# SSD decay differences recast as split float32r matmuls with a shared triangular stationary operand, plus reordering of PE and VectorE work in the group window

A Trainium2 kernel in raw Bass, reviewed for correctness before it was run.

## The reference

~~~python
import jax, jax.numpy as jnp
from jax import lax
import numpy as np
D_MODEL = 2048
BATCH = 1
SEQ = 256
DEPTH = 1
D_MIX = 2 * D_MODEL
D_A = D_MIX // 2
CHUNK_A = 128
N_GROUPS_A = 16
D_HEAD_A = D_A // N_GROUPS_A
D_SSM = D_MIX - D_A
SSM_HEAD_DIM = 64
N_SSM_HEADS = D_SSM // SSM_HEAD_DIM
N_SSM_GROUPS = 8
HEADS_PER_GROUP = N_SSM_HEADS // N_SSM_GROUPS
D_STATE = 128
SSM_CONV = 4
SSD_CHUNK = 128
D_XBC = D_SSM + 2 * N_SSM_GROUPS * D_STATE
D_IN = 2 * D_A + D_SSM + D_XBC + N_SSM_HEADS
D_FF = 5632
FFN_CONV = 3
D_PLE = 256
EPS = 1e-6
kernel_name = "hybrid_gmlp_ssd_convffn_ple"
def rms_norm(x, g):
    xf = x.astype(jnp.float32)
    y = xf * lax.rsqrt(jnp.mean(xf * xf, axis=-1, keepdims=True) + EPS)
    return (y * g.astype(jnp.float32)).astype(x.dtype)
def causal_dwconv(x, w, b):
    k_w = w.shape[0]
    s = x.shape[1]
    xp = jnp.pad(x, ((0, 0), (k_w - 1, 0), (0, 0)))
    y = b
    for k in range(k_w):
        y = y + xp[:, k:k + s] * w[k]
    return y
def gmlp_chunk_mixer(uv, ln_g, ln_b, w_s, b_s):
    bn, s, _ = uv.shape
    uv = jax.nn.gelu(uv)
    u, v = jnp.split(uv, 2, axis=-1)
    v = v.reshape(bn, s // CHUNK_A, CHUNK_A, N_GROUPS_A, D_HEAD_A)
    vf = v.astype(jnp.float32)
    mu = jnp.mean(vf, axis=-1, keepdims=True)
    var = jnp.mean(jnp.square(vf - mu), axis=-1, keepdims=True)
    g = ln_g.reshape(N_GROUPS_A, D_HEAD_A).astype(jnp.float32)
    bb = ln_b.reshape(N_GROUPS_A, D_HEAD_A).astype(jnp.float32)
    vn = ((vf - mu) * lax.rsqrt(var + EPS) * g + bb).astype(uv.dtype)
    mask = jnp.tril(jnp.ones((CHUNK_A, CHUNK_A), dtype=bool))
    ws = jnp.where(mask[None], w_s, jnp.zeros_like(w_s))
    sg = jnp.einsum('gts,bcsgd->bctgd', ws, vn) + b_s.T[:, :, None]
    return u * sg.reshape(bn, s, D_A)
def ssd_chunked(xs, dt, a, bm, cm, d_skip):
    bn, s, _ = xs.shape
    nc = s // SSD_CHUNK
    shp = (bn, nc, SSD_CHUNK, N_SSM_GROUPS, HEADS_PER_GROUP)
    x5 = xs.reshape(shp + (SSM_HEAD_DIM,))
    dt5 = dt.reshape(shp)
    b5 = bm.reshape(bn, nc, SSD_CHUNK, N_SSM_GROUPS, D_STATE)
    c5 = cm.reshape(bn, nc, SSD_CHUNK, N_SSM_GROUPS, D_STATE)
    a_dt = dt5 * a.reshape(N_SSM_GROUPS, HEADS_PER_GROUP)
    x_dt = x5 * dt5[..., None]
    a_cs = jnp.cumsum(a_dt, axis=2)
    a_t = jnp.moveaxis(a_cs, 2, -1)
    diff = a_t[..., :, None] - a_t[..., None, :]
    mask = jnp.tril(jnp.ones((SSD_CHUNK, SSD_CHUNK), dtype=bool))
    l_mat = jnp.exp(jnp.where(mask, diff, -jnp.inf))
    scores = jnp.einsum('bclgn,bcsgn->bcgls', c5, b5)
    y_diag = jnp.einsum('bcgrls,bcsgrp->bclgrp', scores[:, :, :, None] * l_mat, x_dt)
    decay_states = jnp.exp(a_cs[:, :, -1:] - a_cs)
    states = jnp.einsum('bclgn,bclgrp->bcgrpn', b5, x_dt * decay_states[..., None])
    chunk_decay = jnp.exp(a_cs[:, :, -1])
    def step(h, inp):
        dec, st = inp
        return dec[..., None, None] * h + st, h
    h0 = jnp.zeros((bn, N_SSM_GROUPS, HEADS_PER_GROUP, SSM_HEAD_DIM, D_STATE), jnp.float32)
    _, h_in = lax.scan(step, h0, (jnp.moveaxis(chunk_decay, 1, 0), jnp.moveaxis(states, 1, 0)))
    h_in = jnp.moveaxis(h_in, 0, 1)
    y_off = jnp.einsum('bclgn,bcgrpn->bclgrp', c5, h_in) * jnp.exp(a_cs)[..., None]
    y = y_diag + y_off + d_skip.reshape(N_SSM_GROUPS, HEADS_PER_GROUP, 1) * x5
    return y.reshape(bn, s, D_SSM)
def mamba2_mixer(z, xbc, dt_raw, conv_w, conv_b, dt_bias, a_log, d_skip, norm_g):
    bn, s, _ = z.shape
    xbc = jax.nn.silu(causal_dwconv(xbc, conv_w, conv_b))
    n_bc = N_SSM_GROUPS * D_STATE
    xs = xbc[..., :D_SSM].astype(jnp.float32)
    bm = xbc[..., D_SSM:D_SSM + n_bc].astype(jnp.float32)
    cm = xbc[..., D_SSM + n_bc:].astype(jnp.float32)
    dt = jax.nn.softplus(dt_raw.astype(jnp.float32) + dt_bias.astype(jnp.float32))
    a = -jnp.exp(a_log.astype(jnp.float32))
    y = ssd_chunked(xs, dt, a, bm, cm, d_skip.astype(jnp.float32))
    y = y * jax.nn.silu(z.astype(jnp.float32))
    yg = y.reshape(bn, s, N_SSM_GROUPS, D_SSM // N_SSM_GROUPS)
    yg = yg * lax.rsqrt(jnp.mean(yg * yg, axis=-1, keepdims=True) + EPS)
    y = yg.reshape(bn, s, D_SSM) * norm_g.astype(jnp.float32)
    return y.astype(z.dtype)
def setup_inputs(seed: int = 0) -> dict:
    key = jax.random.key(seed)
    ks = jax.random.split(key, 32)
    f32 = jnp.float32
    nrm = lambda k, shape, scale: jax.random.normal(k, shape, f32) * scale
    gain = lambda k, n: 1.0 + 0.05 * jax.random.normal(k, (DEPTH, n), f32)
    dt0 = jnp.exp(jax.random.uniform(ks[5], (DEPTH, N_SSM_HEADS), f32,
                                     np.log(1e-3).astype(np.float32), np.log(1e-1).astype(np.float32)))
    dt_bias = dt0 + jnp.log(-jnp.expm1(-dt0))
    return {
        "x": jax.random.normal(ks[0], (BATCH, SEQ, D_MODEL), f32),
        "p": jax.random.normal(ks[1], (DEPTH, BATCH, SEQ, D_PLE), f32),
        "norm_mix_g": gain(ks[2], D_MODEL),
        "w_in": nrm(ks[3], (DEPTH, D_MODEL, D_IN), D_MODEL ** -0.5),
        "ln_a_g": gain(ks[4], D_A),
        "ln_a_b": nrm(ks[6], (DEPTH, D_A), 0.02),
        "w_s": nrm(ks[7], (DEPTH, N_GROUPS_A, CHUNK_A, CHUNK_A), CHUNK_A ** -0.5),
        "b_s": 1.0 + nrm(ks[8], (DEPTH, N_GROUPS_A, CHUNK_A), 0.1),
        "norm_a_g": gain(ks[9], D_A),
        "conv_ssm_w": nrm(ks[10], (DEPTH, SSM_CONV, D_XBC), SSM_CONV ** -0.5),
        "conv_ssm_b": nrm(ks[11], (DEPTH, D_XBC), 0.02),
        "dt_bias": dt_bias,
        "a_log": jnp.log(jax.random.uniform(ks[12], (DEPTH, N_SSM_HEADS), f32, 1.0, 16.0)),
        "d_skip": 1.0 + nrm(ks[13], (DEPTH, N_SSM_HEADS), 0.1),
        "ssm_norm_g": gain(ks[14], D_SSM),
        "w_out": nrm(ks[15], (DEPTH, D_MIX, D_MODEL), D_MIX ** -0.5),
        "norm_ffn_g": gain(ks[16], D_MODEL),
        "w_up": nrm(ks[17], (DEPTH, D_MODEL, 2 * D_FF), D_MODEL ** -0.5),
        "conv_ffn_w": nrm(ks[18], (DEPTH, FFN_CONV, 2 * D_FF), FFN_CONV ** -0.5),
        "conv_ffn_b": nrm(ks[19], (DEPTH, 2 * D_FF), 0.02),
        "w_down": nrm(ks[20], (DEPTH, D_FF, D_MODEL), D_FF ** -0.5),
        "norm_ple_g": gain(ks[21], D_MODEL),
        "w_ple_gate": nrm(ks[22], (DEPTH, D_MODEL, D_MODEL), D_MODEL ** -0.5),
        "w_ple": nrm(ks[23], (DEPTH, D_PLE, D_MODEL), D_PLE ** -0.5),
        "norm_final_g": 1.0 + 0.05 * jax.random.normal(ks[24], (D_MODEL,), f32),
    }
def reference(x, p, norm_mix_g, w_in, ln_a_g, ln_a_b, w_s, b_s, norm_a_g,
              conv_ssm_w, conv_ssm_b, dt_bias, a_log, d_skip, ssm_norm_g, w_out,
              norm_ffn_g, w_up, conv_ffn_w, conv_ffn_b, w_down,
              norm_ple_g, w_ple_gate, w_ple, norm_final_g):
    h = x
    o_z = 2 * D_A
    o_xbc = o_z + D_SSM
    o_dt = o_xbc + D_XBC
    for i in range(DEPTH):
        a = rms_norm(h, norm_mix_g[i])
        proj = a @ w_in[i]
        y_a = gmlp_chunk_mixer(proj[..., :o_z], ln_a_g[i], ln_a_b[i], w_s[i], b_s[i])
        y_a = rms_norm(y_a, norm_a_g[i])
        y_b = mamba2_mixer(proj[..., o_z:o_xbc], proj[..., o_xbc:o_dt], proj[..., o_dt:],
                           conv_ssm_w[i], conv_ssm_b[i], dt_bias[i], a_log[i], d_skip[i],
                           ssm_norm_g[i])
        h = h + jnp.concatenate([y_a, y_b], axis=-1) @ w_out[i]
        f = rms_norm(h, norm_ffn_g[i])
        hid = causal_dwconv(f @ w_up[i], conv_ffn_w[i], conv_ffn_b[i])
        gate, up = jnp.split(hid, 2, axis=-1)
        h = h + (jax.nn.silu(gate) * up) @ w_down[i]
        g_ple = jax.nn.sigmoid(rms_norm(h, norm_ple_g[i]) @ w_ple_gate[i])
        h = h + g_ple * (p[i] @ w_ple[i])
    return rms_norm(h, norm_final_g)
_drawn_inputs = setup_inputs
def setup_inputs(seed=0):
    import zlib
    import numpy as np
    out = dict(_drawn_inputs(seed))
    spreads = {}
    factors = {'ln_a_g': 4.049,
     'ln_a_b': 22.097,
     'conv_ssm_b': 4.062,
     'conv_ffn_b': 5.389,
     'norm_ple_g': 8.0}
    for name, (base, spread) in spreads.items():
        noise = np.random.default_rng([zlib.crc32(name.encode()), seed]).standard_normal(out[name].shape)
        drawn = base * np.exp(spread * noise) if base else spread * noise
        out[name] = __import__('jax').numpy.asarray(drawn.astype(out[name].dtype))
    for name, factor in factors.items():
        out[name] = (out[name] * factor).astype(out[name].dtype)
    return out
~~~

## The kernel before

This version passed the check below.

Parts that the change does not touch are left out, as marked.

~~~python
from contextlib import ExitStack
import concourse.bass as bass
from concourse import mybir
F32 = mybir.dt.float32
F32R = mybir.dt.float32r
ALU = mybir.AluOpType
ACT = mybir.ActivationFunctionType
AX = mybir.AxisListType
P = 128
SEQ = 256
NT = SEQ // P
D = 2048
KD = D // P
NB = 512
NBLK = D // NB
BT = NB // P
GROUPS = 8
HPG = 4
HD = 64
GC = HPG * HD
HEADS = GROUPS * HPG
D_FF = 5632
KF = D_FF // P
FB = D_FF // NB
D_PLE = 256
EPS = 1e-6
KC = 2
SLOTS = 4
CB = KD // KC
CF = KF // KC
# ... lines 31 to 35 left out
CHUNK_D = (F0 + 2 * FB) * CB
CHUNK_P = CHUNK_D + NBLK * CF
CHUNK_E = CHUNK_P + NBLK
CHUNKS = CHUNK_E + NBLK * CB
AHEAD = 12
A_Z, A_VU, A_P, A_E = 0, 4, 12, 16
V_G, V_O, V_F, V_D = 0, 8, 16, 38
C_MIX, C_FFN, C_PLE, C_A, C_SSM, C_BS = 0, 16, 32, 48, 64, 80
C_CONV = 96
C_CONVF = C_CONV + GROUPS * BT * 5
N_PRM = C_CONVF + 2 * KF * 4
class Order:
    def __init__(self, sem):
        self.sem, self.n, self.i, self.per = sem, 0, 0, 0
    def mark(self, instruction):
        instruction.then_inc(self.sem, 1)
        self.n += 1
    def wait(self, engine):
        engine.wait_ge(self.sem, self.per * self.i + self.n)
    def enter(self, i, per, first=0):
# ... lines 56 to 61 left out
def build(nc, x, xT, wstream, wdt, prm_d, rows_d, wsT_d, ln_d, pT_d, gf_d, out):
    ctx = ExitStack()
    with ctx:
        def sb(stack, name, shape, dt=F32):
            return stack.enter_context(nc.sbuf_tensor(name, shape, dt))
        def sem(name):
            return ctx.enter_context(nc.semaphore(name))
# ... lines 69 to 95 left out
        ssG, rG = cols(2), cols(2)
        mv, rs, nm = cols(16, 8, 2), cols(8), cols(8)
        bst = cols(48, 8, 6)
        z4 = h[:, :].rearrange("p (g t c) -> p g t c", g=GROUPS, t=NT)
        v = h[:, 0:1024].rearrange("p (t c) -> p t c", t=NT)
        u = h[:, 1024:2048].rearrange("p (t c) -> p t c", t=NT)
        wsT = h[:, 2048:2560].rearrange("p (g t) -> p g t", g=BT)
        lnr = h[:, 2560:3584].rearrange("p (a c) -> p a c", a=2)
        mix = ExitStack()
        yBH = sb(mix, "yBH", [P, KD, SEQ], F32R)
        yBL = sb(mix, "yBL", [P, KD, SEQ], F32R)
        yAH = sb(mix, "yAH", [P, KD, SEQ], F32R)
        yAL = sb(mix, "yAL", [P, KD, SEQ], F32R)
        upper = sb(mix, "upper", [P, P])
        lower = sb(mix, "lower", [P, P])
        rows = sb(mix, "rows", [P, 3, HEADS])
        dts = sb(mix, "dts", [P, 8, NT * HEADS])
        dt, adt, ea, acc, sq_, dtu, dte, dtq = (dts[:, n, :] for n in range(8))
        ed = sb(mix, "ed", [P, HEADS])
        start = ExitStack()
        xTs = sb(start, "xTs", [P, KD, SEQ])
        wdtr = sb(start, "wdtr", [P, KD, HEADS])
        wdtH = sb(start, "wdtH", [P, KD, P], F32R)
        wdtL = sb(start, "wdtL", [P, KD, P], F32R)
        dtT = sb(start, "dtT", [P, SEQ])
        start.close()
        xs = sb(mix, "xs", [P, BT, 3 + SEQ])
        cv = sb(mix, "cv", [P, BT, SEQ])
        xtok = sb(mix, "xtok", [P, NT, GC])
        btok = sb(mix, "btok", [P, P])
        ct = sb(mix, "ct", [P, P])
        xdt = sb(mix, "xdt", [P, NT, GC])
        xdd = sb(mix, "xdd", [P, GC])
        ld = sb(mix, "ld", [P, NT, HPG, P])
        sc = sb(mix, "sc", [P, NT, P])
        E = sb(mix, "E", [P, NT, HPG, P])
        stT = sb(mix, "stT", [P, GC])
        yx = sb(mix, "yx", [P, NT, GC])
        y = sb(mix, "y", [P, NT, GC])
        yo = sb(mix, "yo", [P, GC])
        mix.close()
        ffn = ExitStack()
        guH = sb(ffn, "guH", [P, KF, SEQ], F32R)
        guL = sb(ffn, "guL", [P, KF, SEQ], F32R)
        xf = sb(ffn, "xf", [P, BT, 2 + SEQ])
        cfG = sb(ffn, "cfG", [P, BT, SEQ])
        cfU = sb(ffn, "cfU", [P, BT, SEQ])
        pH = sb(ffn, "pH", [P, KC, SEQ], F32R)
        pL = sb(ffn, "pL", [P, KC, SEQ], F32R)
# ... lines 145 to 153 left out
        ps = [ctx.enter_context(nc.psum_tensor(f"ps{n}", [P, NB], F32)) for n in range(8)]
        def tok_bank(block, t):
            return ps[2 * (block % 2) + t]
        raw_in = [sem(f"raw_in{j}") for j in range(SLOTS)]
        wh_ready, wl_ready, chunk_used = sem("wh_ready"), sem("wl_ready"), sem("chunk_used")
        act_evac, dve_evac = sem("act_evac"), sem("dve_evac")
        xT_in = [sem(f"xT_in{j}") for j in range(4)]
        prm_in, rows_in, x_in, wdt_in, x2_in = (sem(n) for n in ("prm_in", "rows_in", "x_in", "wdt_in", "x2_in"))
        const_ready, masks_ready = sem("const_ready"), sem("masks_ready")
        ah_ready, al_ready = sem("ah_ready"), sem("al_ready")
        ss0_ready, r0_ready, dg_ready, rbmm_done, rb_ready = (
            sem(n) for n in ("ss0_ready", "r0_ready", "dg_ready", "rbmm_done", "rb_ready"))
        wdth_ready, wdtl_ready, dtmm_done, csmm_done = (
            sem(n) for n in ("wdth_ready", "wdtl_ready", "dtmm_done", "csmm_done"))
        wpad_ready, dtt_ready, dtu_ready, dte_ready, adt_ready, ea_ready = (
            sem(n) for n in ("wpad_ready", "dtt_ready", "dtu_ready", "dte_ready", "adt_ready", "ea_ready"))
        dttr_done = sem("dttr_done")
        cv0_ready, conv_ready, silu_ready = sem("cv0_ready"), sem("conv_ready"), sem("silu_ready")
        ld_ready, diff_done, exp_ready = sem("ld_ready"), sem("diff_done"), sem("exp_ready")
        xtr_done, scores_done, tok_ready = sem("xtr_done"), sem("scores_done"), sem("tok_ready")
        btok_ready, ct_ready = sem("btok_ready"), sem("ct_ready")
        xd_ready, yx_ready, st_done, st_ready = sem("xd_ready"), sem("yx_ready"), sem("st_done"), sem("st_ready")
        m_ready, y_done, y_ready = sem("m_ready"), sem("y_done"), sem("y_ready")
        ssg_ready, rg_ready, yn_ready = sem("ssg_ready"), sem("rg_ready"), sem("yn_ready")
        ytr_done, yh_ready, yl_ready = sem("ytr_done"), sem("yh_ready"), sem("yl_ready")
        ws_in, ws_ready, mv_ready, rs_ready, vn_ready = (
            sem(n) for n in ("ws_in", "ws_ready", "mv_ready", "rs_ready", "vn_ready"))
        sg_done, ya_ready, ssa_ready, yatr_done, yah_ready, yal_ready = (
            sem(n) for n in ("sg_done", "ya_ready", "ssa_ready", "yatr_done", "yah_ready", "yal_ready"))
        sa_ready, ra_ready = sem("sa_ready"), sem("ra_ready")
        hcopy_done, ssh_ready, htr_done, fh_ready, fl_ready = (
            sem(n) for n in ("hcopy_done", "ssh_ready", "htr_done", "fh_ready", "fl_ready"))
        sh_ready, rh_ready = sem("sh_ready"), sem("rh_ready")
        pads_ready, fpads_ready = sem("pads_ready"), sem("fpads_ready")
# ... lines 188 to 191 left out
        hf_ready, ssf_ready, sf_ready, rf_ready, out_ready, stored = (
            sem(n) for n in ("hf_ready", "ssf_ready", "sf_ready", "rf_ready", "out_ready", "stored"))
        by_tensor = (y_done, sg_done, diff_done)
        by_vector = (y_ready, yl_ready, gul_ready, yal_ready, fl_ready, dve_evac)
        by_scalar = (st_ready, ssh_ready)
        by_gpsimd = (yx_ready, hcopy_done)
# ... lines 198 to 213 left out
        def _(pool):
# ... lines 215 to 218 left out
            def rsqrt(dst, src, inverse, done):
                order.mark(tt(dst, src, inverse[:, 0:NT], ALU.mult))
                order.wait(pool)
                order.mark(tt(dst, dst, eps[:, 0:NT], ALU.add))
                order.wait(pool)
                tt(dst, dst, half[:, 0:NT], ALU.pow).then_inc(done, 1)
            pool.memset(eps, EPS).then_inc(const_ready, 1)
            pool.memset(inv_d, 1.0 / D).then_inc(const_ready, 1)
            pool.memset(inv_g, 1.0 / GC).then_inc(const_ready, 1)
            pool.memset(half, -0.5).then_inc(const_ready, 1)
            pool.memset(ones[:, :], 1.0).then_inc(const_ready, 1)
            pool.memset(ident[:, :], 0.0).then_inc(const_ready, 1)
            pool.wait_ge(const_ready, 6)
            pool.affine_select(out=ident[:, :], in_=ident[:, :], compare_op=ALU.not_equal, fill=1.0, base=0,
                               pattern=[[-1, P]], channel_multiplier=1).then_inc(const_ready, 1)
            pool.affine_select(out=upper[:, :], in_=ones[:, :], compare_op=ALU.is_ge, fill=0.0, base=0,
                               pattern=[[1, P]], channel_multiplier=-1).then_inc(masks_ready, 1)
            pool.affine_select(out=lower[:, :], in_=ones[:, :], compare_op=ALU.is_ge, fill=0.0, base=-1,
                               pattern=[[-1, P]], channel_multiplier=1).then_inc(masks_ready, 1)
            for part in (wdtH, wdtL):
                pool.memset(part[:, :, HEADS:P].bitcast(F32), 0.0).then_inc(wpad_ready, 1)
            pool.wait_ge(ss0_ready, 1)
            rsqrt(r0, ss0, inv_d, r0_ready)
            pool.wait_ge(r0_ready, 1)
            pool.wait_ge(const_ready, 7)
            for t in range(NT):
                pool.tensor_scalar(dg[:, t, :], ident[:, :], r0[:, t:t + 1], None, ALU.mult).then_inc(dg_ready, 1)
            pool.wait_ge(dttr_done, 1)
            pool.memset(xs[:, :, 0:3], 0.0).then_inc(pads_ready, 1)
            pool.wait_ge(adt_ready, 1)
            pool.wait_ge(ea_ready, 1)
            def ln_factors(i):
                pool.wait_ge(ws_in, i * 32 + 32)
                pool.wait_ge(mv_ready, i + 1)
                order.mark(tt(rs, mv[:, :, 1], eps, ALU.add))
                order.wait(pool)
                tt(rs, rs, half, ALU.pow).then_inc(rs_ready, 1)
                pool.wait_ge(rs_ready, i * 2 + 1)
                tt(nm, mv[:, :, 0], rs, ALU.mult).then_inc(rs_ready, 1)
                pool.affine_select(out=wsT, in_=wsT, compare_op=ALU.is_ge, fill=0.0, base=0,
                                   pattern=[[0, BT], [1, P]], channel_multiplier=-1).then_inc(ws_ready, 1)
            def window(g, one, two):
                if two:
                    pool.wait_ge(tok_ready, g)
                    pool.wait_ge(y_done, g)
                    for c in range(NT):
                        d_c = dt[:, bass.ds(g * HPG + (c * HEADS - HPG), HPG)].unsqueeze(2)\
                            .broadcast_to([P, HPG, HD])
                        ins = tt(xdt[:, c, :].rearrange("p (h e) -> p h e", h=HPG),
                                 xtok[:, c, :].rearrange("p (h e) -> p h e", h=HPG), d_c, ALU.mult)
                        if c == 0:
                            order.mark(ins)
                    order.wait(pool)
                    tt(xdd[:, :].rearrange("p (h e) -> p h e", h=HPG),
                       xdt[:, 0, :].rearrange("p (h e) -> p h e", h=HPG),
                       ed[:, bass.ds(g * HPG - HPG, HPG)].unsqueeze(2).broadcast_to([P, HPG, HD]),
                       ALU.mult).then_inc(xd_ready, 1)
                    pool.wait_ge(y_ready, g)
                    skip = rows[:, 2, bass.ds(g * HPG - HPG, HPG)].unsqueeze(2).broadcast_to([P, HPG, HD])
                    for c in range(NT):
                        ins = tt(yx[:, c, :].rearrange("p (h e) -> p h e", h=HPG),
                                 xtok[:, c, :].rearrange("p (h e) -> p h e", h=HPG), skip, ALU.mult)
                    ins.then_inc(yx_ready, 1)
                if one:
                    pool.wait_ge(diff_done, g * 2 + 1)
                    for c in range(NT):
                        a_c = adt[:, bass.ds(g * HPG + c * HEADS, HPG)].unsqueeze(2).broadcast_to([P, HPG, P])
                        tt(ld[:, c, :, :], lower[:, :].unsqueeze(1).broadcast_to([P, HPG, P]), a_c,
                           ALU.mult).then_inc(ld_ready, 1)
                if not one:
                    ln_factors(0)
                if two:
                    pool.wait_ge(ssg_ready, g)
                    rsqrt(rG, ssG, inv_g, rg_ready)
            window(0, True, False)
            with pool.Fori(1, GROUPS) as g:
                order.enter(g, 3, 1)
                window(g, True, True)
            order.leave(GROUPS - 1)
            window(GROUPS, False, True)
            with pool.Fori(1, NBLK) as i:
                order.enter(i, 1, 1)
                ln_factors(i)
            order.leave(NBLK - 1)
            pool.wait_ge(sa_ready, 1)
            rsqrt(rA, sA, inv_d, ra_ready)
            with pool.Fori(0, NBLK) as n:
                pool.wait_ge(dve_evac, n * 2 + (V_O + 2) + 1)
                pool.tensor_copy(h3[:, :, bass.ds(n * NB, NB)], hb).then_inc(hcopy_done, 1)
            pool.memset(xf[:, :, 0:2], 0.0).then_inc(fpads_ready, 1)
            pool.wait_ge(sh_ready, 1)
# ... lines 310 to 313 left out
            with pool.Fori(0, NBLK // 2) as i:
                pool.wait_ge(dve_evac, i * 2 + (V_D + 1) + 1)
                pool.tensor_copy(h3[:, :, bass.ds(i * 2 * NB, NB)], hb).then_inc(hcopy_done, 1)
            pool.wait_ge(sp_ready, 1)
            rsqrt(rP, sP, inv_d, rp_ready)
# ... lines 319 to 321 left out
        def _(act):
# ... lines 323 to 330 left out
            def splits(lo, hi):
                while lo < hi:
                    if lo % SLOTS == 0 and hi - lo >= 2 * SLOTS:
                        with act.Fori(lo // SLOTS, hi // SLOTS) as r:
                            for j in range(SLOTS):
# ... lines 336 to 370 left out
            act.wait_ge(wdt_in, 16)
            fn(wdtH[:, :, 0:HEADS], wdtr[:, :, :], ACT.Copy).then_inc(wdth_ready, 1)
            for j in range(SLOTS):
                split(2, j)
            act.wait_ge(r0_ready, 1)
            for b in range(NBLK):
# ... lines 377 to 385 left out
                act.wait_ge(dtmm_done, 1)
                fn(dtT[0:HEADS, :], ps[4][0:HEADS, 0:SEQ], ACT.Copy).then_inc(dtt_ready, 1)
                act.wait_ge(rbmm_done, 1)
                fn(rb[:, :], ps[6][:, 0:SEQ], ACT.Copy).then_inc(rb_ready, 1)
# ... lines 390 to 392 left out
                act.wait_ge(rows_in, 16)
                order.wait(act)
                fn(dte, dte, ACT.Exp, scale=-1.0).then_inc(dte_ready, 1)
                fn(rows[:, 1, :], rows[:, 1, :], ACT.Exp).then_inc(dte_ready, 1)
                splits(q0 + 3, q0 + CB - 1)
                act.wait_ge(csmm_done, 1)
                fn(ea, ps[7][:, 0:NT * HEADS], ACT.Exp)
                fn(ed[:, :], ps[7][:, P:P + HEADS], ACT.Exp).then_inc(ea_ready, 1)
                splits(q0 + CB - 1, q0 + CB)
            def xtok_evac(g):
# ... lines 403 to 417 left out
            def y_evac(g):
# ... lines 419 to 423 left out
                ins.then_inc(yh_ready, 1)
            def window(g, s, two):
                if two:
                    xtok_evac(g)
# ... lines 428 to 452 left out
                for c in range(NT):
                    act.wait_ge(diff_done, g * 2 + (c + 1) + 1)
                    fn(E[:, c, :, :].rearrange("p h l -> p (h l)"), ps[6 + c][:, :], ACT.Exp).then_inc(exp_ready, 1)
                s(6)
                if two:
# ... lines 458 to 526 left out
            with act.Fori(0, FB) as i:
                for b, cf in enumerate((cfG, cfU)):
# ... lines 529 to 545 left out
                    else:
                        s(4, 5)
                        act.wait_ge(gu_ready, i + 1)
                        fn(guH[:, bass.ds(i * BT, BT), :], cfU[:, :, :], ACT.Copy).then_inc(guh_ready, 1)
                        s(5, 8)
            act.wait_ge(fconv_ready, 2 * FB)
# ... lines 552 to 605 left out
        def _(dve):
# ... lines 607 to 610 left out
            def split(r, j):
                dve.wait_ge(wh_ready, r * SLOTS + (j + 1))
                tt(wL[:, j, :, :], raw[:, j, :, :], wH[:, j, :, :].bitcast(F32), ALU.subtract).then_inc(wl_ready, 1)
            def splits(lo, hi):
                while lo < hi:
# ... lines 616 to 632 left out
            for k in range(KD):
# ... lines 634 to 636 left out
                stt(aL[:, k, :], xTs[:, k, :], prm[:, C_MIX + k:C_MIX + k + 1], aH[:, k, :].bitcast(F32),
                    ALU.mult, ALU.subtract).then_inc(al_ready, 1)
                if k % 2 == 1:
                    split(k // 2 // SLOTS, k // 2 % SLOTS)
            dve.wait_ge(wdth_ready, 1)
            tt(wdtL[:, :, 0:HEADS], wdtr[:, :, :], wdtH[:, :, 0:HEADS].bitcast(F32),
               ALU.subtract).then_inc(wdtl_ready, 1)
            splits(2 * SLOTS, AHEAD + (NBLK - 1) * CB)
            q = AHEAD + (NBLK - 1) * CB
# ... lines 646 to 649 left out
            for t in range(NT):
                ins = stt(dtu[:, t * HEADS:(t + 1) * HEADS], ps[5][:, t * HEADS:(t + 1) * HEADS], r0[:, t:t + 1], rows[:, 0, :],
                          ALU.mult, ALU.add)
            ins.then_inc(dtu_ready, 1)
            splits(q + 2, q + 4)
            dve.wait_ge(dte_ready, 2)
            order.mark(ts(dtq, dte, 2.0, None, ALU.add))
            order.wait(dve)
            order.mark(dve.reciprocal(dtq, dtq))
            order.wait(dve)
            order.mark(tt(dte, dte, dtq, ALU.mult))
            order.wait(dve)
            order.mark(tt(dtq, dte, dte, ALU.mult))
            order.wait(dve)
            terms = 8
            order.mark(ts(acc, dtq, 1.0 / (2 * terms + 1), None, ALU.mult))
            for n in range(terms - 1, 0, -1):
                order.wait(dve)
                order.mark(stt(acc, acc, 1.0 / (2 * n + 1), dtq, ALU.add, ALU.mult))
            order.wait(dve)
            order.mark(stt(acc, acc, 1.0, dte, ALU.add, ALU.mult))
            order.mark(ts(dtu, dtu, 0.0, None, ALU.max))
            order.wait(dve)
            order.mark(stt(dt, acc, 2.0, dtu, ALU.mult, ALU.add))
            order.wait(dve)
            for t in range(NT):
                ins = stt(adt[:, t * HEADS:(t + 1) * HEADS], dt[:, t * HEADS:(t + 1) * HEADS], -1.0, rows[:, 1, :],
                          ALU.mult, ALU.mult)
            ins.then_inc(adt_ready, 1)
            splits(q + 4, q + CB)
            dve.wait_ge(rb_ready, 1)
            dve.wait_ge(pads_ready, 1)
            dve.wait_ge(ea_ready, 1)
            rb2 = rb[:, :].unsqueeze(1).broadcast_to([P, 2, SEQ])
            def products_evac(g):
                dve.wait_ge(scores_done, g)
                dve.tensor_copy(btok[:, :], ps[5][:, 0:P]).then_inc(btok_ready, 1)
                order.mark(tt(sc[:, :, :], ps[5][:, P:3 * P].rearrange("p (c l) -> p c l", c=NT),
                              upper[:, :].unsqueeze(1).broadcast_to([P, NT, P]), ALU.mult))
                dve.wait_ge(exp_ready, g * 2)
                order.wait(dve)
                for c in range(NT):
                    ins = tt(E[:, c, :, :], E[:, c, :, :], sc[:, c, :].unsqueeze(1).broadcast_to([P, HPG, P]),
                             ALU.mult)
                ins.then_inc(m_ready, 1)
            def output(g):
                dve.wait_ge(y_done, g + 1)
                dve.wait_ge(yx_ready, g + 1)
                order.mark(tt(y[:, :, :].rearrange("p t c -> p (t c)"), ps[6][:, :],
                              yx[:, :, :].rearrange("p t c -> p (t c)"), ALU.add))
                order.mark(tt(yo[:, :].rearrange("p (h e) -> p h e", h=HPG),
                              ps[7][:, 0:GC].rearrange("p (h e) -> p h e", h=HPG),
                              ea[:, bass.ds(g * HPG + (HEADS - HPG), HPG)].unsqueeze(2).broadcast_to([P, HPG, HD]),
                              ALU.mult))
                order.wait(dve)
                order.mark(tt(y[:, 1, :], y[:, 1, :], yo[:, :], ALU.add))
                order.wait(dve)
                tt(y[:, :, :], y[:, :, :], z4[:, bass.ds(g - 1, 1), :, :].rearrange("p g t c -> p (g t) c"),
                   ALU.mult).then_inc(y_ready, 1)
            def y_evac(g):
                dve.wait_ge(yh_ready, g)
                for m in range(2):
                    k = bass.ds(g * 2 + (m - 2), 1)
                    ins = stt(yBL[:, k, :].rearrange("p a c -> p (a c)"), ps[5][:, m * SEQ:(m + 1) * SEQ],
                              prm[:, bass.ds(g * 2 + (C_SSM + m - 2), 1)],
                              yBH[:, k, :].rearrange("p a c -> p (a c)").bitcast(F32), ALU.mult, ALU.subtract)
                ins.then_inc(yl_ready, 1)
            def window(g, b, s, two):
                dve.wait_ge(chunk_used, g * CB + (G0 + 1) * CB)
# ... lines 719 to 721 left out
                ins.then_inc(dve_evac, 1)
                if two:
                    products_evac(g)
                s(0)
                dve.wait_ge(cv0_ready, g + 1)
                for tap in (2, 1, 0):
                    for m in range(BT):
                        ins = stt(cv[:, m, :], xs[:, m, tap:tap + SEQ],
                                  prm[:, bass.ds(g * (5 * BT) + (C_CONV + 5 * m + tap), 1)], cv[:, m, :],
                                  ALU.mult, ALU.add)
                    if tap:
                        order.mark(ins)
                        order.wait(dve)
                    else:
                        ins.then_inc(conv_ready, 1)
                for c in range(1, 4):
                    s(c)
                if two:
                    output(g)
                for c in range(4, 7):
                    s(c)
                if two:
                    y_evac(g)
                s(7)
            window(0, 0, lambda c: split(3 + 2 * G0 + c // 4, c % 4), False)
            with dve.Fori(0, (GROUPS - 2) // 2) as i:
                order.enter(i, 12)
                for b in range(2):
                    window(i * 2 + (1 + b), 1 - b, lambda c: split(i * 4 + (5 + 2 * G0 + 2 * b + c // 4), c % 4), True)
            order.leave((GROUPS - 2) // 2)
            window(GROUPS - 1, 1, lambda c: split(1 + 2 * V0 + c // 4, c % 4), True)
            def v_window(i, s, ssd):
                if ssd:
                    products_evac(GROUPS)
                s(0, 1)
                dve.wait_ge(act_evac, i * 2 + (A_VU + 1))
                for t in range(NT):
                    for gg in range(BT):
                        ins = dve.bn_stats(bst[:, t * BT + gg, :], v[:, t, gg * P:(gg + 1) * P])
                order.mark(ins)
                order.wait(dve)
                s(1, 2)
                for n in range(NT * BT):
# ... lines 765 to 768 left out
                for t in range(NT):
                    for gg in range(BT):
                        n = t * BT + gg
                        ins = ts(v[:, t, gg * P:(gg + 1) * P], v[:, t, gg * P:(gg + 1) * P],
                                 rs[:, n:n + 1], nm[:, n:n + 1], ALU.mult, ALU.subtract)
                order.mark(ins)
                s(3, 4)
                if ssd:
                    output(GROUPS)
                dve.wait_ge(ws_in, i * 32 + 32)
                order.wait(dve)
                order.mark(tt(v, v, lnr[:, 0, :].unsqueeze(1).broadcast_to([P, NT, NB]), ALU.mult))
                order.wait(dve)
                tt(v, v, lnr[:, 1, :].unsqueeze(1).broadcast_to([P, NT, NB]), ALU.add).then_inc(vn_ready, 1)
                s(4, 7)
                if ssd:
# ... lines 785 to 839 left out
            with dve.Fori(0, FB) as i:
                order.enter(i, 2)
                for b, cf in enumerate((cfG, cfU)):
# ... lines 843 to 852 left out
                    for tap in (1, 0):
# ... lines 854 to 857 left out
                        if tap:
                            order.mark(ins)
                            s(2, 3)
                            order.wait(dve)
                        else:
                            ins.then_inc(fconv_ready, 1)
# ... lines 864 to 872 left out
                    tt(guL[:, bass.ds(i * BT, BT), :], cfU[:, :, :], guH[:, bass.ds(i * BT, BT), :].bitcast(F32),
                       ALU.subtract).then_inc(gul_ready, 1)
                    s(6, 8)
                order.leave(FB)
            q = CHUNK_D + AHEAD
            splits(q, q + 4)
            dve.wait_ge(ph_ready, 1)
            tt(pL[:, :, :], praw, pH[:, :, :].bitcast(F32), ALU.subtract).then_inc(pl_ready, 1)
            splits(q + 4, CHUNK_D + CF + SLOTS)
            for n in range(NBLK):
# ... lines 883 to 910 left out
            for n in range(NBLK):
                blk = slice(n * NB, (n + 1) * NB)
                dve.wait_ge(act_evac, A_E + n + 1)
                order.mark(tt(gate[:, :, :], gate[:, :, :], pw[:, :, blk], ALU.mult))
                order.wait(dve)
                tt(h3[:, :, blk], h3[:, :, blk], gate[:, :, :], ALU.add).then_inc(hf_ready, 1)
                hi = min(q + CB, CHUNKS)
# ... lines 918 to 926 left out
        def _(pe):
            for first in by_tensor:
                pe.sem_inc(first, 1)
            mm = pe.matmul
            def tok_chunk(chunk, slot, high, low, k0, blk, first, last):
                pe.wait_ge(wl_ready, chunk + 1)
                for kk in range(KC):
                    for t in range(NT):
                        tok = slice(t * P, (t + 1) * P)
                        for n, (a, w) in enumerate(((high, wH), (high, wL), (low, wH))):
                            ins = mm(tok_bank(blk, t)[:, :], a[:, k0 + kk, tok], w[:, slot, kk, :],
                                     start=first and kk == 0 and n == 0, stop=last and kk == KC - 1 and n == 2)
                ins.then_inc(chunk_used, 1)
            def ch_chunk(chunk, slot, k0, blk, first, last):
                pe.wait_ge(wl_ready, chunk + 1)
                for kk in range(KC):
                    for m in range(BT):
                        out_m = ps[2 * (blk % 2) + m // 2][:, (m % 2) * SEQ:(m % 2 + 1) * SEQ]
                        for n, (w, a) in enumerate(((wH, aH), (wH, aL), (wL, aH))):
                            ins = mm(out_m, w[:, slot, kk, m * P:(m + 1) * P], a[:, k0 + kk, :],
                                     start=first and kk == 0 and n == 0 and m % 2 == 0,
                                     stop=last and kk == KC - 1 and n == 2, skip_group_check=True)
                ins.then_inc(chunk_used, 1)
            def transposes(src, banks):
                for m in range(BT):
                    for t in range(NT):
                        ins = pe.transpose(ps[banks + m // 2][:, (m % 2) * SEQ + t * P:(m % 2) * SEQ + (t + 1) * P],
                                           src[:, t, m * P:(m + 1) * P], ident[:, :])
                return ins
            def spread(n):
                pe.wait_ge(dg_ready, n * NT)
                mm(ps[6][:, 0:SEQ], ones[:, :], dg[:, :, :].rearrange("p t c -> p (t c)"), start=True,
                   stop=True).then_inc(rbmm_done, 1)
            def ssd_decays(g):
                pe.wait_ge(y_ready, g + 1)
                for c in range(NT):
                    pe.wait_ge(ld_ready, g * 2 + (c + 1))
                    for hh in range(HPG):
                        ins = mm(ps[6 + c][:, hh * P:(hh + 1) * P], ld[:, c, hh, :], upper[:, :], start=True, stop=True)
                    ins.then_inc(diff_done, 1)
            def ssd_scores(g):
                pe.wait_ge(silu_ready, g + 1)
                pe.wait_ge(st_ready, g + 1)
                pe.wait_ge(yl_ready, g + 1)
                for t in range(NT):
                    pe.transpose(ps[4][:, t * GC:t * GC + P], cv[:, 0, t * P:(t + 1) * P], ident[:, :])
                    ins = pe.transpose(ps[4][:, t * GC + P:(t + 1) * GC], cv[:, 1, t * P:(t + 1) * P], ident[:, :])
                ins.then_inc(xtr_done, 1)
                pe.transpose(ps[5][:, 0:P], cv[:, 2, 0:P], ident[:, :])
                for c in range(NT):
                    chunk = slice(c * P, (c + 1) * P)
                    ins = mm(ps[5][:, (c + 1) * P:(c + 2) * P], cv[:, 2, chunk], cv[:, 3, chunk], start=True, stop=True)
                ins.then_inc(scores_done, 1)
            def ssd_states(g):
                pe.wait_ge(btok_ready, g + 1)
                pe.wait_ge(xd_ready, g + 1)
                mm(ps[4][:, 0:GC], btok[:, :], xdd[:, :], start=True, stop=True).then_inc(st_done, 1)
            def ssd_outputs(g):
                pe.wait_ge(ct_ready, g + 1)
                pe.wait_ge(m_ready, g + 1)
                pe.wait_ge(st_ready, g + 1 + 1)
                for c in range(NT):
                    for hh in range(HPG):
                        mm(ps[6][:, c * GC + hh * HD:c * GC + (hh + 1) * HD], E[:, c, hh, :],
                           xdt[:, c, hh * HD:(hh + 1) * HD], start=True, stop=True)
                mm(ps[7][:, 0:GC], ct[:, :], stT[:, :], start=True, stop=True).then_inc(y_done, 1)
            def ssd_transposes(g):
                pe.wait_ge(yn_ready, g + 1)
                for m in range(2):
# ... lines 996 to 1008 left out
            for k in range(KD):
                for n, (w, a) in enumerate(((wdtH, aH), (wdtH, aL), (wdtL, aH))):
                    ins = mm(ps[4][:, 0:SEQ], w[:, k, :], a[:, k, :], start=k == 0 and n == 0,
                             stop=k == KD - 1 and n == 2)
            ins.then_inc(dtmm_done, 1)
            spread(1)
            pe.wait_ge(act_evac, A_Z + 3)
            for c in range(CB):
                ch_chunk(G0 * CB + c, c % SLOTS, KC * c, G0, c == 0, c == CB - 1)
                if c == 0:
                    pe.wait_ge(dtt_ready, 1)
                    for t in range(NT):
                        ins = pe.transpose(ps[5][:, t * HEADS:(t + 1) * HEADS], dtT[0:HEADS, t * P:(t + 1) * P],
                                           ident[0:HEADS, 0:HEADS])
                    ins.then_inc(dttr_done, 1)
                if c == 6:
                    pe.wait_ge(adt_ready, 1)
                    mm(ps[7][:, 0:NT * HEADS], upper[:, :], adt, start=True, stop=True)
                    mm(ps[7][:, P:P + HEADS], lower[:, :], adt[:, 0:HEADS], start=True, stop=True)\
                        .then_inc(csmm_done, 1)
            def with_ssd(g, one, two, block_chunk):
                for c in range(CB):
                    block_chunk(c)
                    if c == 1 and two:
                        ssd_states(g - 1)
                    if c == 3 and two:
                        ssd_outputs(g - 1)
                    if c == 5 and two:
                        ssd_transposes(g - 1)
                    if c == 5 and one:
                        ssd_decays(g)
                    if c == 7 and one:
                        ssd_scores(g)
            def g_block(g, blk, two):
                with_ssd(g, True, two, lambda c: ch_chunk(g * CB + ((G0 + 1) * CB + c), c % SLOTS, KC * c, blk,
                                                          c == 0, c == CB - 1))
            pe.wait_ge(act_evac, A_Z + 4)
            g_block(0, 1, False)
            with pe.Fori(0, (GROUPS - 2) // 2) as i:
                for b in range(2):
                    pe.wait_ge(dve_evac, i * 2 + (b + 2))
                    g_block(i * 2 + (1 + b), b, True)
            def vu_block(i, b, side):
                for c in range(CB):
                    tok_chunk(i * (2 * CB) + ((V0 + b) * CB + c), c % SLOTS, aH, aL, KC * c, b, c == 0, c == CB - 1)
                    side(c)
            def spatial(i):
                pe.wait_ge(vn_ready, i + 1)
                pe.wait_ge(ws_ready, i + 1)
                for t in range(NT):
                    for gg in range(BT):
                        ins = mm(ps[4 + t][:, gg * P:(gg + 1) * P], wsT[:, gg, :], v[:, t, gg * P:(gg + 1) * P],
                                 start=True, stop=True)
                ins.then_inc(sg_done, 1)
            def ya_transposes(i):
# ... lines 1064 to 1066 left out
            pe.wait_ge(dve_evac, V_G + GROUPS)
            with_ssd(GROUPS - 1, True, True,
                     lambda c: tok_chunk(V0 * CB + c, c % SLOTS, aH, aL, KC * c, 0, c == 0, c == CB - 1))
            pe.wait_ge(dve_evac, V_G + GROUPS + 1)
            with_ssd(GROUPS, False, True,
                     lambda c: tok_chunk((V0 + 1) * CB + c, c % SLOTS, aH, aL, KC * c, 1, c == 0, c == CB - 1))
            pe.wait_ge(yl_ready, GROUPS + 1)
            spatial(0)
            pe.wait_ge(act_evac, A_VU + 1)
# ... lines 1076 to 1160 left out
def kernel(**inputs):
# ... lines 1162 to 1206 left out
    args = [nc.dram_tensor(k, v.shape, F32, kind="ExternalInput").ap() for k, v in arrays.items()]
    out = nc.dram_tensor("out", (SEQ, D), F32, kind="ExternalOutput").ap()
# ... lines 1209 to 1212 left out
~~~

## The change

The change computes the per-head segment sums of the SSD decay with the 0/1 triangle as the shared stationary operand and `upper * a` as the moving operand, so one 512-column matmul covers four heads. `adt` is split into float32r high and low parts, which gives two fast float32r matmuls per chunk in place of four fp32 ones while keeping fp32-level accuracy. In addition, `ssd_decays` now precedes `ssd_transposes`, `output(g)` runs one weight split earlier, and the first transposes of `ssd_scores` no longer wait for `yl_ready`, so the engines wait on each other less.

~~~diff
--- before.py
+++ after.py
@@ -107,11 +107,14 @@
         yAH = sb(mix, "yAH", [P, KD, SEQ], F32R)
         yAL = sb(mix, "yAL", [P, KD, SEQ], F32R)
         upper = sb(mix, "upper", [P, P])
         lower = sb(mix, "lower", [P, P])
+        lowerR = sb(mix, "lowerR", [P, P], F32R)
         rows = sb(mix, "rows", [P, 3, HEADS])
         dts = sb(mix, "dts", [P, 8, NT * HEADS])
         dt, adt, ea, acc, sq_, dtu, dte, dtq = (dts[:, n, :] for n in range(8))
+        adtH = sb(mix, "adtH", [P, NT * HEADS], F32R)
+        adtL = sb(mix, "adtL", [P, NT * HEADS], F32R)
         ed = sb(mix, "ed", [P, HEADS])
         start = ExitStack()
         xTs = sb(start, "xTs", [P, KD, SEQ])
         wdtr = sb(start, "wdtr", [P, KD, HEADS])
@@ -125,9 +128,10 @@
         btok = sb(mix, "btok", [P, P])
         ct = sb(mix, "ct", [P, P])
         xdt = sb(mix, "xdt", [P, NT, GC])
         xdd = sb(mix, "xdd", [P, GC])
-        ld = sb(mix, "ld", [P, NT, HPG, P])
+        uaH = sb(mix, "uaH", [P, NT, HPG, P], F32R)
+        uaL = sb(mix, "uaL", [P, NT, HPG, P], F32R)
         sc = sb(mix, "sc", [P, NT, P])
         E = sb(mix, "E", [P, NT, HPG, P])
         stT = sb(mix, "stT", [P, GC])
         yx = sb(mix, "yx", [P, NT, GC])
@@ -168,9 +172,9 @@
         wpad_ready, dtt_ready, dtu_ready, dte_ready, adt_ready, ea_ready = (
             sem(n) for n in ("wpad_ready", "dtt_ready", "dtu_ready", "dte_ready", "adt_ready", "ea_ready"))
         dttr_done = sem("dttr_done")
         cv0_ready, conv_ready, silu_ready = sem("cv0_ready"), sem("conv_ready"), sem("silu_ready")
-        ld_ready, diff_done, exp_ready = sem("ld_ready"), sem("diff_done"), sem("exp_ready")
+        ua_ready, diff_done, exp_ready = sem("ua_ready"), sem("diff_done"), sem("exp_ready")
         xtr_done, scores_done, tok_ready = sem("xtr_done"), sem("scores_done"), sem("tok_ready")
         btok_ready, ct_ready = sem("btok_ready"), sem("ct_ready")
         xd_ready, yx_ready, st_done, st_ready = sem("xd_ready"), sem("yx_ready"), sem("st_done"), sem("st_ready")
         m_ready, y_done, y_ready = sem("m_ready"), sem("y_done"), sem("y_ready")
@@ -234,8 +238,10 @@
             pool.affine_select(out=upper[:, :], in_=ones[:, :], compare_op=ALU.is_ge, fill=0.0, base=0,
                                pattern=[[1, P]], channel_multiplier=-1).then_inc(masks_ready, 1)
             pool.affine_select(out=lower[:, :], in_=ones[:, :], compare_op=ALU.is_ge, fill=0.0, base=-1,
                                pattern=[[-1, P]], channel_multiplier=1).then_inc(masks_ready, 1)
+            pool.wait_ge(masks_ready, 2)
+            pool.tensor_copy(lowerR[:, :], lower[:, :]).then_inc(masks_ready, 1)
             for part in (wdtH, wdtL):
                 pool.memset(part[:, :, HEADS:P].bitcast(F32), 0.0).then_inc(wpad_ready, 1)
             pool.wait_ge(ss0_ready, 1)
             rsqrt(r0, ss0, inv_d, r0_ready)
@@ -244,9 +250,9 @@
             for t in range(NT):
                 pool.tensor_scalar(dg[:, t, :], ident[:, :], r0[:, t:t + 1], None, ALU.mult).then_inc(dg_ready, 1)
             pool.wait_ge(dttr_done, 1)
             pool.memset(xs[:, :, 0:3], 0.0).then_inc(pads_ready, 1)
-            pool.wait_ge(adt_ready, 1)
+            pool.wait_ge(adt_ready, 2)
             pool.wait_ge(ea_ready, 1)
             def ln_factors(i):
                 pool.wait_ge(ws_in, i * 32 + 32)
                 pool.wait_ge(mv_ready, i + 1)
@@ -281,11 +287,14 @@
                     ins.then_inc(yx_ready, 1)
                 if one:
                     pool.wait_ge(diff_done, g * 2 + 1)
                     for c in range(NT):
-                        a_c = adt[:, bass.ds(g * HPG + c * HEADS, HPG)].unsqueeze(2).broadcast_to([P, HPG, P])
-                        tt(ld[:, c, :, :], lower[:, :].unsqueeze(1).broadcast_to([P, HPG, P]), a_c,
-                           ALU.mult).then_inc(ld_ready, 1)
+                        for part, a_dt in ((uaH, adtH), (uaL, adtL)):
+                            a_c = a_dt[:, bass.ds(g * HPG + c * HEADS, HPG)].bitcast(F32).unsqueeze(2)\
+                                .broadcast_to([P, HPG, P])
+                            ins = tt(part[:, c, :, :], upper[:, :].unsqueeze(1).broadcast_to([P, HPG, P]), a_c,
+                                     ALU.mult)
+                        ins.then_inc(ua_ready, 1)
                 if not one:
                     ln_factors(0)
                 if two:
                     pool.wait_ge(ssg_ready, g)
@@ -675,8 +684,12 @@
             for t in range(NT):
                 ins = stt(adt[:, t * HEADS:(t + 1) * HEADS], dt[:, t * HEADS:(t + 1) * HEADS], -1.0, rows[:, 1, :],
                           ALU.mult, ALU.mult)
             ins.then_inc(adt_ready, 1)
+            dve.wait_ge(adt_ready, 1)
+            order.mark(dve.tensor_copy(adtH[:, :], adt))
+            order.wait(dve)
+            tt(adtL[:, :], adt, adtH[:, :].bitcast(F32), ALU.subtract).then_inc(adt_ready, 1)
             splits(q + 4, q + CB)
             dve.wait_ge(rb_ready, 1)
             dve.wait_ge(pads_ready, 1)
             dve.wait_ge(ea_ready, 1)
@@ -733,13 +746,13 @@
                         order.mark(ins)
                         order.wait(dve)
                     else:
                         ins.then_inc(conv_ready, 1)
-                for c in range(1, 4):
+                for c in range(1, 3):
                     s(c)
                 if two:
                     output(g)
-                for c in range(4, 7):
+                for c in range(3, 7):
                     s(c)
                 if two:
                     y_evac(g)
                 s(7)
@@ -959,20 +972,21 @@
                    stop=True).then_inc(rbmm_done, 1)
             def ssd_decays(g):
                 pe.wait_ge(y_ready, g + 1)
                 for c in range(NT):
-                    pe.wait_ge(ld_ready, g * 2 + (c + 1))
-                    for hh in range(HPG):
-                        ins = mm(ps[6 + c][:, hh * P:(hh + 1) * P], ld[:, c, hh, :], upper[:, :], start=True, stop=True)
-                    ins.then_inc(diff_done, 1)
+                    pe.wait_ge(ua_ready, g * 2 + (c + 1))
+                    mm(ps[6 + c][:, :], lowerR[:, :], uaH[:, c, :, :].rearrange("p h l -> p (h l)"),
+                       start=True, stop=False)
+                    mm(ps[6 + c][:, :], lowerR[:, :], uaL[:, c, :, :].rearrange("p h l -> p (h l)"),
+                       start=False, stop=True).then_inc(diff_done, 1)
             def ssd_scores(g):
                 pe.wait_ge(silu_ready, g + 1)
                 pe.wait_ge(st_ready, g + 1)
-                pe.wait_ge(yl_ready, g + 1)
                 for t in range(NT):
                     pe.transpose(ps[4][:, t * GC:t * GC + P], cv[:, 0, t * P:(t + 1) * P], ident[:, :])
                     ins = pe.transpose(ps[4][:, t * GC + P:(t + 1) * GC], cv[:, 1, t * P:(t + 1) * P], ident[:, :])
                 ins.then_inc(xtr_done, 1)
+                pe.wait_ge(yl_ready, g + 1)
                 pe.transpose(ps[5][:, 0:P], cv[:, 2, 0:P], ident[:, :])
                 for c in range(NT):
                     chunk = slice(c * P, (c + 1) * P)
                     ins = mm(ps[5][:, (c + 1) * P:(c + 2) * P], cv[:, 2, chunk], cv[:, 3, chunk], start=True, stop=True)
@@ -1032,12 +1046,12 @@
                     if c == 1 and two:
                         ssd_states(g - 1)
                     if c == 3 and two:
                         ssd_outputs(g - 1)
-                    if c == 5 and two:
-                        ssd_transposes(g - 1)
                     if c == 5 and one:
                         ssd_decays(g)
+                    if c == 6 and two:
+                        ssd_transposes(g - 1)
                     if c == 7 and one:
                         ssd_scores(g)
             def g_block(g, blk, two):
                 with_ssd(g, True, two, lambda c: ch_chunk(g * CB + ((G0 + 1) * CB + c), c % SLOTS, KC * c, blk,
~~~

## The check

The check is the build for the chip, then a run in the instruction-level simulator with its race detector on. The run must end, and the outputs must be finite and agree with the reference within bounds. The ways it can end:

A. it passes
B. a data race: two accesses to the same memory (SBUF, PSUM or DRAM) that nothing orders, a PSUM bank conflict among them
C. a semaphore race: a wait that different increments can meet, or an increment or clear that is not ordered with a wait and can change what the wait sees
D. deadlock or hang: instructions wait on each other for ever, whether the build finds the cycle, the simulator stops, or the run times out
E. NaN or inf turns up in an output or on the way
F. wrong values: finite, but they differ from the reference by more than the check allows
G. a read of memory that was never written or still holds another tile's data, or an access out of bounds
H. the build refuses the kernel: no space, an operand or instruction that the hardware rules do not allow, or a check of the builder such as low-precision accumulation
I. the chip stops the program with an error

## The review, before the run

**Algebra.** The old product was `ld.T @ upper`, the sum over k of lower[k,s]·a[k]·upper[k,l]. The new one has stationary `lowerR[k,s]` and moving `upper[k,l]*a[k,h]`, which gives the same sum at column h·128+l. ACT still reads `ps[6 + c][:, :]` as (h l). The first matmul has `start=True` over the whole 512-column bank and the second accumulates, with no other group open in that bank.

**Numerics.** `lowerR` is exactly 0/1. `adtH` is rounded once and `adtL` holds the rounded remainder. Pool multiplies both by 0 or 1, so nothing more is lost. Weights and activations already use this split.

**adt split on DVE.** `dve.wait_ge(adt_ready, 1)` orders the copy after both `adt` writes. A mark and a wait order the subtraction after `adtH`. `adt_ready` ends at 2: PE's cumulative sum needs 1 and Pool waits for 2. The extra mark sits before the loops, so it only shifts the running count. Marks per DVE window stay 1+2+3=6, matching `order.enter(i, 12)` for two windows.

**lowerR.** Pool waits `masks_ready` ≥ 2 before the copy. PE is ordered after it by `ua_ready`, a later Pool increment.

**uaH/uaL.** For each c the increment is on the uaL product, which follows uaH on the same in-order engine. That makes 2 per group against `g * 2 + (c + 1)`. For reuse, Pool waits `diff_done` ≥ 2g+1, which is the initial 1 plus both chunks of every earlier group. `diff_done` sits on the second matmul, so both parts have been read.

**SBUF space and overlay.** The arrays opened after `start.close()` grow from about 29.7 KB to 33.8 KB per partition, under the 35.8 KB `start` occupied. Mix grows by 1 KB to about 105,984 bytes, under the visible FFN arrays at 106,528. uaL now lies on wdtH, and E lies on wdtH and wdtL. Pool first writes uaL after `dttr_done`, `adt_ready` and `ea_ready`, all later than the PE reads of those weights.

**PSUM banks 6 and 7.** `ssd_decays` still waits `y_ready` ≥ g+1, so `output` has finished reading. For group 0, `ea_ready` reaches PE through Pool and covers the earlier ACT reads of both banks.

**PSUM banks 4 and 5.** The early transposes in `ssd_scores` touch only bank 4, freed by `st_ready` ≥ g+1, which ACT raises after both xtok and state evacuation. Bank 5 is read by `y_evac`. The moved `yl_ready` wait still precedes its first overwrite.

**Deadlock from the PE reorder.** Decays(g) need `ua_ready` and `y_ready`. Pool makes ua before it waits for `ssg_ready`, so ua does not depend on the normalisation. Transposes(g-1) need `yn_ready`, which needs Pool's rsqrt and ACT but not the exps. The old PE order already forced ACT to do yn before the exps. ACT's `s(6)` needs chunk 6 used, which now comes before the transposes.

**Deadlock from the DVE reorder.** The split `s(c)` feeds block chunk c+4. `output(g)` waits for `y_done` from PE at c==3, and chunk 3 was split by `s(7)` of the previous window. Nothing before it needs this window's `s(3)`. In the last window PE reaches c==6 with only `s(2)` done, so later transposes close no cycle there.

**Operands.** Both matmul operands are float32r, contiguous, 512 columns into one bank. Reads of adtH/adtL are bitcast to F32, as elsewhere. Float32r output from GpSimd tensor ops is not shown in the visible old code, though DVE and ACT write it.

**Least trust.** The ACT lines around yn, the exps and `y_evac` are omitted, so the claim that decays before transposes closes no cycle rests on inference from the old order. Pool writing float32r comes second.

Chances: A 86%, B 4%, C 1%, D 3%, E 0.5%, F 1.5%, G 1%, H 2.5%, I 0.5%.

Forecast: A.

## The result

The version passed the check.

## Why

No earlier failing try is shown, so the explanation is read from the code. The run shows that the whole version built, ended without a reported race, and stayed within bounds.

**Accumulating in banks 6 and 7.** The old code made four closed products per bank, each with `start=True, stop=True`. The new code opens one group per bank: the `uaH` matmul has `start=True, stop=False`, and the `uaL` matmul has `start=False, stop=True`. The page "PSUM — Partial Sum Buffer" of the Trainium skill says that a starting matmul clears the written-bits of its whole bank on the quadrants it writes. Both matmuls cover all 512 columns and no other PE instruction stands between them, so the second adds. On a chip, a second `start=True` would have left only the low part.

**Same product.** Output [s, h·128+l] is the sum over k of the product of `lower[k,s]`, `upper[k,l]` and a[k,h]. ACT still reads it as `p h l`. Entries with l ≤ s sum to zero and become exp(0) = 1. The factor `sc`, already multiplied by `upper`, removes those with l < s.

**The adt split.** `adt_ready` now rises twice. `dve.wait_ge(adt_ready, 1)` precedes the copy, and a mark and a wait precede the subtraction. Pool waits for 2. A wait left at 1 would have let Pool read `adtH` or `adtL` too soon. `ea_ready` would not have helped, because its chain through PE needs only the first increment.

**ua_ready.** The increment stands after the inner loop, so it rises once per chunk, on the `uaL` product. This matches `g * 2 + (c + 1)`. Inside the inner loop it would have risen four times per group, and PE could have read `uaL` before its write. For reuse, Pool waits for `diff_done` at 2g+1: the initial 1 plus two per earlier group. That increment sits on the second matmul, after both parts are read.

**Reused space.** Counting without padding, the arrays after `start.close()` take 33,840 bytes per partition against 35,840 for the start arrays. `uaL` falls on old `wdtH` bytes. Pool writes it only after `dttr_done`, which PE raises after its last read of `wdtH`.

**Banks 4 and 5.** The early transposes write only bank 4, which `st_ready` at g+1 frees. The `yl_ready` wait still stands before `pe.transpose(ps[5][:, 0:P], ...)`. Dropping it instead of moving it would have let PE overwrite bank 5 under `y_evac`.

**New order of work.** `s(c)` splits block chunk c+4. `output(g)` needs PE to reach c==3, whose chunk was split by `s(7)` of the window before. The decays need `y_ready` and `ua_ready`, and Pool makes `ua` before it waits for `ssg_ready`. The transposes at c==6 follow chunk 6, split by `s(2)`, and the use of chunk 6, which frees the slot that `s(6)` fills, comes before them. No cycle closes in the printed waits.

The run does not isolate any of these causes. Several ACT lines are left out, so the order on that engine is partly inferred. The slips named above were not run, and no gain in speed is shown.

## On a chip

A run on a chip is not shown, so the numbers that GpSimd writes into float32r tensors there and any saving in time stay open. That one increment on the `uaL` product also vouches for `uaH` fits the page "GPSIMD Engine Reference" of the Trainium skill, by which each core finishes its share of one instruction before starting the next and completion needs every core's writes landed.

## The review in hindsight

The forecast of A was right. The step that decided it was following each moved wait to what it protects: "The moved `yl_ready` wait still precedes its first overwrite" for bank 5, and `st_ready` at g+1 for bank 4. The count of `ua_ready` and `diff_done` per group, and the byte count of the reused arrays, closed the other large risks.

The deadlock argument was well built. "The old PE order already forced ACT to do yn before the exps" follows from the old version having passed: its PE waited for `yn_ready` before the decays that the exps wait for. It holds if ACT makes yn, which is not printed, and the review named that place as the one to trust least.

One step is thinner than it reads. "In the last window PE reaches c==6 with only `s(2)` done" carries the mapping of the group windows over to `v_window`, whose splits are partly left out. The run agrees with it but does not show it separately.

## What to carry to other kernels

When one product becomes a high and a low part that accumulate, check that exactly one matmul starts the bank's group, and that the completion increment sits on the last part both for the producer and for the reader that frees the buffers. When a wait is moved later, list every bank and buffer touched between its old and new place and find what else frees each one. When a semaphore gains a second increment, revisit every wait on it and decide which value each reader needs. When work is reordered across engines, map each split to the chunk it feeds before judging whether a cycle can close.
